# A change to a kernel

A Trainium2 kernel in raw Bass. Each change is traced through the code before it is run; then its result is given, and at the end why.

## The inputs

From the reference program:

~~~python
D_MODEL = 1024
BATCH = 1
SEQ = 1024
DEPTH = 1
GRID_W = 64
CTX_LEN = 256
EPS = 1e-6
POS_BASE = 10000.0
ML_WIDTH = D_MODEL // 2
N_ML_HEADS = 4
ML_HEAD_DIM = ML_WIDTH // N_ML_HEADS
ML_CHUNK = 64
CONV_W = 3
N_ML_GATES = 4 * N_ML_HEADS
GLA_V_WIDTH = D_MODEL - ML_WIDTH
GLA_K_WIDTH = GLA_V_WIDTH // 2
N_GLA_HEADS = 4
GLA_KEY_DIM = GLA_K_WIDTH // N_GLA_HEADS
GLA_VAL_DIM = GLA_V_WIDTH // N_GLA_HEADS
GLA_RANK = 16
GLA_GATE_TAU = 16.0
GLA_CHUNK = 16
N_EXPERTS = 16
EC_FACTOR = 2
D_EXPERT = D_MODEL
OFF_ML_Q = 0
OFF_ML_K = OFF_ML_Q + ML_WIDTH
OFF_ML_V = OFF_ML_K + ML_WIDTH
OFF_ML_O = OFF_ML_V + ML_WIDTH
OFF_ML_G = OFF_ML_O + ML_WIDTH
OFF_GLA_Q = OFF_ML_G + N_ML_GATES
OFF_GLA_K = OFF_GLA_Q + GLA_K_WIDTH
OFF_GLA_V = OFF_GLA_K + GLA_K_WIDTH
OFF_GLA_R = OFF_GLA_V + GLA_V_WIDTH
OFF_GLA_A = OFF_GLA_R + GLA_V_WIDTH
PROJ_WIDTH = OFF_GLA_A + 2 * GLA_RANK
kernel_name = "hybrid_mlstm_gla_ec_moe_prefix_dit"
_drawn_inputs = setup_inputs
def setup_inputs(seed: int = 0) -> dict:
    key = jax.random.key(seed)
    ks = jax.random.split(key, 24)
    D, E, F = D_MODEL, N_EXPERTS, D_EXPERT
    def nrm(k, shape, scale):
        return scale * jax.random.normal(k, shape, jnp.float32)
    gate_base = jnp.repeat(jnp.array([0.0, 3.0, 0.0, 3.0], jnp.float32), N_ML_HEADS)
    return {
        "x": nrm(ks[0], (BATCH, SEQ, D), 1.0),
        "c": nrm(ks[1], (BATCH, D), 1.0),
        "ctx": nrm(ks[2], (BATCH, CTX_LEN, D), 1.0),
        "c_ctx": nrm(ks[3], (D,), 1.0),
        "w_ada": nrm(ks[4], (DEPTH, D, 6 * D), 0.5 * D ** -0.5),
        "b_ada": nrm(ks[5], (DEPTH, 6 * D), 0.02),
        "g_mix_pre": 1.0 + nrm(ks[6], (DEPTH, D), 0.05),
        "g_mix_post": 1.0 + nrm(ks[7], (DEPTH, D), 0.05),
        "g_ffn_pre": 1.0 + nrm(ks[8], (DEPTH, D), 0.05),
        "g_ffn_post": 1.0 + nrm(ks[9], (DEPTH, D), 0.05),
        "w_in": nrm(ks[10], (DEPTH, D, PROJ_WIDTH), D ** -0.5),
        "conv_qk": nrm(ks[11], (DEPTH, CONV_W, 2 * ML_WIDTH), 0.5),
        "b_ml_gates": gate_base + nrm(ks[12], (DEPTH, N_ML_GATES), 0.1),
        "w_gla_a2": nrm(ks[13], (DEPTH, 2, GLA_RANK, GLA_K_WIDTH), GLA_RANK ** -0.5),
        "b_gla_a": nrm(ks[14], (DEPTH, 2, GLA_K_WIDTH), 0.1),
        "g_ml_norm": 1.0 + nrm(ks[15], (DEPTH, ML_WIDTH), 0.05),
        "g_gla_norm": 1.0 + nrm(ks[16], (DEPTH, GLA_V_WIDTH), 0.05),
        "w_out": nrm(ks[17], (DEPTH, D, D), D ** -0.5),
        "w_router": nrm(ks[18], (DEPTH, D, E), D ** -0.5),
        "w_e_gate": nrm(ks[19], (DEPTH, E, D, F), D ** -0.5),
        "w_e_up": nrm(ks[20], (DEPTH, E, D, F), D ** -0.5),
        "w_e_down": nrm(ks[21], (DEPTH, E, F, D), F ** -0.5),
    }
def setup_inputs(seed=0):
    import zlib
    import numpy as np
    out = dict(_drawn_inputs(seed))
    spreads = {}
    factors = {'g_ffn_post': 4.588, 'g_ml_norm': 3.217}
    for name, (base, spread) in spreads.items():
        noise = np.random.default_rng([zlib.crc32(name.encode()), seed]).standard_normal(out[name].shape)
        drawn = base * np.exp(spread * noise) if base else spread * noise
        out[name] = __import__('jax').numpy.asarray(drawn.astype(out[name].dtype))
    for name, factor in factors.items():
        out[name] = (out[name] * factor).astype(out[name].dtype)
    return out
~~~

## The kernel

This version passes the check below. Parts that the changes do not touch are left out, as marked.

~~~python
from contextlib import ExitStack
import numpy as np
import concourse.bass as bass
from concourse import mybir
F32 = mybir.dt.float32
F32R = mybir.dt.float32r
U32 = mybir.dt.uint32
ALU = mybir.AluOpType
ACT = mybir.ActivationFunctionType
AX = mybir.AxisListType
ds = bass.ds
P = 128
D = 1024
SEQ = 1024
CTX = 256
ALL = CTX + SEQ
EPS = 1e-6
GRID_W = 64
POS_BASE = 10000.0
ML_W = 512
NH = 4
HD = 128
GK_W = 256
GV_W = 512
RANK = 16
TAU = 16.0
N_EXP = 16
CAP = 2 * SEQ // N_EXP
F = D
KC = D // P
TC = CTX // P
TL = SEQ // P
TA = TC + TL
UW = 256
OFF_Q, OFF_K, OFF_V, OFF_O, OFF_G = 0, 512, 1024, 1536, 2048
OFF_GQ = OFF_G + 4 * NH
OFF_GK = OFF_GQ + GK_W
OFF_GV = OFF_GK + GK_W
OFF_R = OFF_GV + GV_W
OFF_A = OFF_R + GV_W
# ... lines 41 to 47 left out
NSMALL = _n
COLS = dict(_cols)
ADA_FIRST = list(range(8))
ADA_REST = list(range(8, 24))
IN_UNITS = ["G", "k0", "k1", "q0", "q1", "v0", "v1", "gk", "gq", "gv0", "gv1", "o0", "o1", "r0", "r1"]
STREAM = [("ada", j) for j in ADA_FIRST]
# ... lines 54 to 61 left out
AT = {("in", n): STREAM.index(("in", IN_UNITS.index(n))) for n in IN_UNITS}
AT |= {("ada", j): STREAM.index(("ada", j)) for j in range(24)}
AT |= {("out", j): STREAM.index(("out", j)) for j in range(4)}
PAIRS = {}
# ... lines 66 to 68 left out
TOK_BANKS = 6
BASE = 16512
KB = 1024
AT_SMALL, AT_HT, AT_RING, AT_OUT = BASE, BASE + 13 * KB, BASE + 93 * KB, BASE + 141 * KB
BANK = 512
EV_C0 = 15
ML_T0 = 4
GLA_SCALE = float(GK_W // NH) ** -0.5
LN_HD = 0.5 * float(np.log(HD))
EU = 12
EH = 4
def build(nc, I, out):
    ctx = ExitStack()
    with ctx:
        def at(name, offset, shape, dt=F32):
            return nc.alloc_sbuf_tensor_at(name, shape, dt, offset=offset)
        def sem(name):
            return ctx.enter_context(nc.semaphore(name))
        xn2_dram = nc.dram_tensor("xn2_dram", [SEQ, D], F32).ap()
        acc_dram = nc.dram_tensor("acc_dram", [SEQ, D], F32).ap()
        psum = ctx.enter_context(nc.psum_tensor("psum", [P, 8 * BANK], F32))
        off = [AT_SMALL]
        def small(name, shape, dt=F32):
            t = at(name, off[0], shape, dt)
            off[0] += (int(np.prod(shape[1:])) * 4 + 31) // 32 * 32
            assert off[0] <= AT_HT, off[0] - AT_SMALL
            return t
# ... lines 96 to 99 left out
        modc = small("modc", [P, 6 * KC, 2])
        amix = small("amix", [P, 2, KC])
        cst = small("cst", [P, 3, TA, 2 * NH])
        ssq = small("ssq", [P, 16])
        rstd = small("rstd", [P, 16])
# ... lines 105 to 113 left out
        def col(name):
            a, b = COLS[name]
            return sm[:, a:b]
        h_hi = at("h_hi", AT_HT, [P, KC, ALL], F32R)
        h_lo = at("h_lo", AT_HT + 40 * KB, [P, KC, ALL], F32R)
        raw = [at(f"raw{s}", AT_RING + 8 * KB * s, [P, KC, UW]) for s in range(2)]
        w_hi = [at(f"w_hi{s}", AT_RING + 16 * KB + 8 * KB * s, [P, KC, UW], F32R) for s in range(2)]
        w_lo = [at(f"w_lo{s}", AT_RING + 32 * KB + 8 * KB * s, [P, KC, UW], F32R) for s in range(2)]
        xs = at("xs", AT_OUT, [P, TA, D])
        pos_l = at("pos_l", AT_OUT + 40 * KB, [P, TL, D // 2])
        h32 = at("h32", AT_OUT + 40 * KB, [P, 2, ALL])
        c_st = at("c_st", AT_OUT + 58 * KB, [P, KC, P], F32R)
        c32 = at("c32", AT_OUT + 62 * KB, [P, 2, KC, 2])
        mod_rows = at("mod_rows", AT_OUT + 63 * KB, [P, 2, UW])
        pos_c = at("pos_c", AT_OUT + 56 * KB, [P, D // 2])
        kT = at("kT", AT_OUT, [P, NH, ALL])
        qT = at("qT", AT_OUT + 20 * KB, [P, NH, SEQ])
        rows_na = at("rows_na", AT_OUT + 36 * KB, [P, 2, ALL])
# ... lines 132 to 136 left out
        def ml(name, n):
            return [at(f"{name}{d}", AT_RING + 2 * KB * (2 * n + d), [P, NH, P]) for d in range(2)]
# ... lines 139 to 152 left out
        def stage(j):
            return ht_f[:, KC + j, CTX + 512:ALL]
# ... lines 155 to 160 left out
        def og(t):
            return ht_f[:, KC + t, CTX:CTX + GV_W]
        def gla_bank(d, j, n):
            return psum[:, BANK * (4 * d + j):BANK * (4 * d + j) + n]
# ... lines 165 to 167 left out
        def two_banks(b):
            v = psum[:, b * BANK:(b + 2) * BANK].rearrange("p (b n) -> p b n", b=2)
            return v[:, :, 0:2 * (HD + 1)].rearrange("p b (j e) -> p b j e", j=2)
        kv_ps, num_ps = two_banks(4), two_banks(6)
        modps = psum[:, 7 * BANK:7 * BANK + 12 * KC].rearrange("p (j r) -> p j r", r=2)
        s_small, s_x, s_pos = sem("s_small"), sem("s_x"), sem("s_pos")
        raw_full = [sem("raw_full0"), sem("raw_full1")]
        hi_ready, lo_ready = sem("hi_ready"), sem("lo_ready")
        konst, ones_set = sem("konst"), sem("ones_set")
# ... lines 177 to 179 left out
        ada_rows, ada_evac, ada_cols = sem("ada_rows"), sem("ada_evac"), sem("ada_cols")
        mod1_ready = sem("mod1_ready")
        ssq_done, std_done, xn_ready = sem("ssq_done"), sem("std_done"), sem("xn_ready")
        xt_ready, h32_ready, h_ready, hhi_ready = sem("xt_ready"), sem("h32_ready"), sem("h_ready"), sem("hhi_ready")
# ... lines 184 to 187 left out
        def wait_used(eng, n):
            kind, j = STREAM[n]
            if kind == "ada" and n < 8:
                eng.wait_ge(ada_rows, n + 1)
            elif n <= AT["in", "q1"]:
                eng.wait_ge(tile_mm, 2 * (n - 8) + 2)
            elif kind == "ada":
                eng.wait_ge(ada_rows, j + 1)
            elif kind == "in" and IN_UNITS[j] in ("gk", "gq"):
                eng.wait_ge(tile_mm, 12 if IN_UNITS[j] == "gk" else 14)
            else:
                name = IN_UNITS[j] if kind == "in" else f"out{j}"
                eng.wait_ge(tok_mm, PAIRS[name][0] + PAIRS[name][1])
        def pair_out(eng, p):
            if p < PAIRS["o0"][0]:
                eng.wait_ge(tok_dve if p % 2 else tok_act, p // 2 + 1 if p % 2 == 0 else (p + 1) // 2)
            elif p < PAIRS["r0"][0]:
                eng.wait_ge(tok_dve, 10 + p - PAIRS["o0"][0] + 1)
            elif p < PAIRS["out0"][0]:
                eng.wait_ge(tok_act, 10 + p - PAIRS["r0"][0] + 1)
            else:
                q = p - PAIRS["out0"][0]
                eng.wait_ge(tok_dve if q % 2 else tok_act, 18 + q // 2 + 1)
        def tok_ps(p, r):
            return psum[:, BANK * (p % TOK_BANKS) + UW * r:BANK * (p % TOK_BANKS) + UW * (r + 1)]
        def tokv(p, r):
            return tok_ps(p, r).rearrange("p (h n) -> p h n", n=HD)
# ... lines 215 to 218 left out
        def at_least(eng, s, v):
            if not isinstance(v, int) or v > 0:
                eng.wait_ge(s, v)
        def scan_steps(eng, front, back):
            def args(t):
                i, d = t // 2, t % 2
                if t < ML_T0:
                    return t, None, d, (i if d == 0 else TC - 1 - i)
                return t, t - ML_T0, d, (i if d == 0 else TC + TA - 1 - i)
# ... lines 228 to 242 left out
        def chunk_cols(c):
            return ds(P * c, P)
# ... lines 245 to 304 left out
        def e_ps(b):
            return psum[:, b * BANK:(b + 2) * BANK]
        def quarter(b, q):
            o = BANK * (b + q % 2) + UW * (q // 2)
            return psum[:, o:o + UW]
        block = ctx.enter_context(nc.Block())
        def t_lat(s):
            return psum[:, 2048 * s:2048 * s + SEQ]
        def t_ctx(s):
            return psum[:, 2048 * s + SEQ:2048 * s + ALL]
        def unit_src(kind, j):
            if kind == "ada":
                return I["w_ada"].rearrange("(k p) n -> p k n", p=P)[:, :, UW * j:UW * (j + 1)]
            return I["w_in_units" if kind == "in" else "w_out_units"][j].rearrange("p (k n) -> p k n", k=KC)
        @block.sync
        def _(sp):
            sp.dma_start(sm[:], I["small"]).then_inc(s_small, 16)
            sp.dma_start(xs[:, 0:TC, :], I["ctx"].rearrange("(t p) d -> p t d", p=P)).then_inc(s_x, 16)
            sp.dma_start(xs[:, TC:TA, :], I["x"].rearrange("(t p) d -> p t d", p=P)).then_inc(s_x, 16)
            for half in range(2):
                sp.dma_start(pos_c[64 * half:64 * half + 64, :], I["pos_col"]).then_inc(s_pos, 16)
                sp.dma_start(pos_l[64 * half:64 * half + 64, :, :],
                             I["pos_row"].rearrange("(t h) n -> h t n", h=2)[half].partition_broadcast(64)).then_inc(s_pos, 16)
            def load_unit(n):
                if n >= 2:
                    sp.wait_ge(hi_ready, n - 1)
                    sp.wait_ge(lo_ready, n - 1)
                sp.dma_start(raw[n % 2][:], unit_src(*STREAM[n])).then_inc(raw_full[n % 2], 16)
            for n in range(EV_C0):
                load_unit(n)
            sp.wait_ge(ml_norm, 4)
            for n in range(EV_C0, AT["out", 0]):
# ... lines 337 to 340 left out
            for half in range(2):
                sp.dma_start(pos_c2[64 * half:64 * half + 64, :], I["pos_col"]).then_inc(s_pr, 16)
            sp.wait_ge(yt_mm, KC)
            sp.dma_start(x_res[:], I["x"].rearrange("(t p) d -> p t d", p=P)).then_inc(s_xr, 16)
            sp.wait_ge(hi_ready, len(STREAM))
            sp.wait_ge(lo_ready, len(STREAM))
            for half in range(2):
                sp.dma_start(pos_r2[64 * half:64 * half + 64, :, :],
                             I["pos_row"].rearrange("(t h) n -> h t n", h=2)[half].partition_broadcast(64)).then_inc(s_pr, 16)
            def expert_src(e, u):
                if 4 <= u < 8:
                    c = slice(UW * (u - 4), UW * (u - 3))
                    return I["w_e_up"][ds(e, 1), :, c].rearrange("o (k p) n -> p (o k) n", p=P)
                w = I["w_e_gate"] if u < 4 else I["w_e_down"]
                r = 2 * P * (u % 4)
                return w[ds(e, 1), r:r + 2 * P, :].rearrange("o (k p) n -> p (o k) n", p=P)
            def load_expert_unit(e, u):
                dst = e_raw[u][:].rearrange("p (k n) -> p k n", k=KC if 4 <= u < 8 else 2)
                sp.dma_start(dst, expert_src(e, u)).then_inc(e_full[u], 16)
# ... lines 360 to 366 left out
            sp.wait_ge(zeros_set, 1)
            sp.dma_start(acc_dram.rearrange("(t p) d -> p t d", p=P), zeros[:].unsqueeze(1).to_broadcast([P, TL, D])).then_inc(acc_zeroed, 16)
            sp.wait_ge(lg_mm, TL)
            for u in range(6, EU):
# ... lines 371 to 385 left out
        def _(pool):
            pool.memset(ident[:], 0.0).then_inc(konst, 1)
            pool.memset(mask_add[:], 0.0).then_inc(konst, 1)
            pool.memset(sel_s[:], 0.0).then_inc(konst, 1)
            pool.memset(one_s[:], 0.0).then_inc(konst, 1)
            pool.wait_ge(konst, 4)
            pool.affine_select(out=ident[:], in_=ident[:], compare_op=ALU.not_equal, fill=1.0, base=0,
                               pattern=[[-1, P]], channel_multiplier=1).then_inc(konst, 1)
            pool.affine_select(out=mask_add[:, 0, :], in_=mask_add[:, 0, :], compare_op=ALU.is_ge, fill=-1e30,
                               base=0, pattern=[[1, P]], channel_multiplier=-1).then_inc(konst, 1)
            pool.affine_select(out=mask_add[:, 1, :], in_=mask_add[:, 1, :], compare_op=ALU.is_ge, fill=-1e30,
                               base=0, pattern=[[-1, P]], channel_multiplier=1).then_inc(konst, 1)
            for d in range(2):
                v = sel_s[:, NH * d:NH * d + NH]
                pool.affine_select(out=v, in_=v, compare_op=ALU.not_equal, fill=1.0, base=-32 * d,
                                   pattern=[[-1, NH]], channel_multiplier=1).then_inc(konst, 1)
            v = one_s[:, :]
            pool.affine_select(out=v, in_=v, compare_op=ALU.not_equal, fill=1.0, base=0,
                               pattern=[[-1, 2]], channel_multiplier=1).then_inc(konst, 1)
            pool.wait_ge(konst, 10)
            pool.affine_select(out=v, in_=v, compare_op=ALU.not_equal, fill=1.0, base=-2,
                               pattern=[[-1, 2]], channel_multiplier=1).then_inc(konst, 1)
            pool.wait_ge(stat_ready, 1)
            pool.wait_ge(tok_mm, 10)
            pool.wait_ge(konst, 11)
            pool.memset(ml_c[:], 0.0).then_inc(ml_zero, 1)
            pool.memset(h_ml[:], 0.0).then_inc(ml_zero, 1)
            pool.memset(sel_r[:], 0.0).then_inc(ml_zero, 1)
            pool.wait_ge(ml_zero, 3)
            for d in range(2):
                v = sel_r[:, NH * d:NH * d + NH, :]
                pool.affine_select(out=v, in_=v, compare_op=ALU.not_equal, fill=1.0, base=-32 * d,
                                   pattern=[[-1, NH], [0, P]], channel_multiplier=1).then_inc(ml_zero, 1)
            pool.wait_ge(conv_act, 8)
            def stage_k(t, l, d, c):
                at_least(pool, kt_mm, t - 1)
                pool.tensor_copy(ml_ks[d][:], kT[:, :, chunk_cols(c)]).then_inc(kst_ready, 1)
# ... lines 423 to 425 left out
            pool.memset(ht_f[:, KC:2 * KC, CTX:CTX + GV_W], 0.0)
            pool.memset(ht_f[:, KC:KC + 2, CTX + 512:ALL], 0.0).then_inc(zero_g, 1)
            pool.wait_ge(s_xr, 16)
            pool.wait_ge(s_pr, 64)
            pool.tensor_tensor(x_res[:, :, 0:D // 2], x_res[:, :, 0:D // 2], pos_r2[:], ALU.add).then_inc(pos_added, 1)
            pool.tensor_tensor(x_res[:, :, D // 2:D], x_res[:, :, D // 2:D],
                               pos_c2[:].unsqueeze(1).to_broadcast([P, TL, D // 2]), ALU.add).then_inc(pos_added, 1)
            pool.wait_ge(x1_ready, TL)
            pool.memset(zeros[:], 0.0).then_inc(zeros_set, 1)
            def gather(e, copied, n):
                pool.tensor_copy(tok_g[:], tokens[:, ds(e, 1)]).then_inc(copied, 1)
                pool.wait_ge(h2_stored, 16 * TL)
                pool.wait_ge(copied, n)
                pool.indirect_dma_start(x_tok[:], None, xn2_dram, bass.IndirectOffsetOnAxis(ap=tok_g[:, 0:1], axis=0)).then_inc(gathered, 16)
            def scatter(e):
                pool.wait_ge(y_free, e + 2)
                pool.tensor_copy(tok_s[:], tokens[:, ds(e, 1)]).then_inc(tok_s_ok, 1)
                pool.wait_ge(acc_zeroed, 16)
                pool.wait_ge(tok_s_ok, e + 1)
                pool.indirect_dma_start(acc_dram, bass.IndirectOffsetOnAxis(ap=tok_s[:, 0:1], axis=0), y_exp[:], None,
                                        compute_op=ALU.add).then_inc(scattered, 16)
                pool.wait_ge(scattered, 16 * e + 16)
                pool.nop().then_inc(y_taken, 1)
# ... lines 449 to 457 left out
        def _(act):
            n_act = [0]
            def act_link(ins):
                n_act[0] += 1
                ins.then_inc(act_seq, 1)
                act.wait_ge(act_seq, n_act[0])
            def split_hi(n):
                act.wait_ge(raw_full[n % 2], 16 * (n // 2 + 1))
                if n >= 2:
                    wait_used(act, n - 2)
                act.activation(w_hi[n % 2][:], raw[n % 2][:], ACT.Copy).then_inc(hi_ready, 1)
            act.wait_ge(s_small, 16)
            cc = col("c").rearrange("p (k r) -> p k r", k=KC)
            act.activation(c32[:, 0, :, :], cc, ACT.Silu).then_inc(c_silu, 1)
            act.wait_ge(s_x, 32)
            act.wait_ge(xn_ready, 1)
            for t in range(TA):
                if t >= 2:
                    act.wait_ge(ssq_done, t - 1)
                act.activation(psum[:, 2048 + D * (t % 2):2048 + D * (t % 2 + 1)], xs[:, t, :], ACT.Square,
                               accum_out=ssq[:, t:t + 1]).then_inc(ssq_done, 1)
            act.wait_ge(ssq_done, TA + 1)
            act.activation(rstd[:, 0:TA], ssq[:, 0:TA], ACT.Sqrt).then_inc(std_done, 1)
            def ada_evac_rows(n):
                act.wait_ge(ada_rows, n + 1)
                if n >= 2:
                    act.wait_ge(ada_cols, n - 1)
                act.activation(mod_rows[:, n % 2, :], psum[:, BANK * (n % 2):BANK * (n % 2) + UW], ACT.Copy).then_inc(ada_evac, 1)
            for n in range(8):
                split_hi(n)
                if n:
                    ada_evac_rows(n - 1)
            ada_evac_rows(7)
            split_hi(8)
            act.wait_ge(mod1_ready, 1)
            for k in range(KC):
                act.wait_ge(xt_ready, k + 1)
                if k >= 2:
                    act.wait_ge(h_ready, k - 1)
                s = k % 2
                act.activation(h32[:, s, 0:CTX], t_ctx(s), ACT.Identity, bias=modc[:, k, 1:2],
                               scale=amix[:, 1, k:k + 1])
                act.activation(h32[:, s, CTX:ALL], t_lat(s), ACT.Identity, bias=modc[:, k, 0:1],
                               scale=amix[:, 0, k:k + 1]).then_inc(h32_ready, 1)
                act.wait_ge(h32_ready, k + 1)
                act.activation(h_hi[:, k, :], h32[:, s, :], ACT.Copy).then_inc(hhi_ready, 1)
            def conv_first(i, part, h, has_ctx):
                dst, j = (kT, NH + h) if part else (qT, h)
                act.wait_ge(tile_mm, i + 1)
                w = col("conv")[:, 2 * NH + j:2 * NH + j + 1]
                s = i % 2
                if part:
                    act.activation(dst[:, h, 0:CTX], t_ctx(s), ACT.Copy, scale=w)
                    act.activation(dst[:, h, CTX:ALL], t_lat(s), ACT.Copy, scale=w).then_inc(conv_mid, 1)
                else:
                    act.activation(dst[:, h, :], t_lat(s), ACT.Copy, scale=w).then_inc(conv_mid, 1)
            def conv_silu(i, part, h):
                act.wait_ge(conv_free, i - 1)
                v = (kT if part else qT)[:, h, :]
                act.activation(v, v, ACT.Silu).then_inc(conv_act, 1)
            split_hi(9)
            for t in range(2):
                act.wait_ge(tile_mm, t + 1)
                dst = gate_rows if t == 0 else row_f
                act.activation(dst[:, 0:CTX], t_ctx(t), ACT.Identity, bias=col("b_gates")[:, t:t + 1])
                act.activation(dst[:, CTX:ALL], t_lat(t), ACT.Identity, bias=col("b_gates")[:, t:t + 1]).then_inc(g_free, 1)
            split_hi(10)
            act.wait_ge(g_free, 2)
            act_link(act.activation(row_a[:], row_f[:], ACT.Abs))
            act_link(act.activation(row_a[:], row_a[:], ACT.Exp, scale=-1.0))
            act.activation(row_a[:], row_a[:], ACT.Ln, bias=1.0).then_inc(row_act, 1)
            conv_first(2, 1, 0, True)
            conv_first(3, 1, 1, True)
            act.wait_ge(row_dve, 1)
            act.activation(rows_na[:, 1, :], rows_na[:, 1, :], ACT.Exp).then_inc(row_act, 1)
            act.activation(row_f[:], row_f[:], ACT.Exp).then_inc(row_act, 1)
            act.activation(row_m[:], row_m[:], ACT.Exp, scale=-1.0, bias=ln_hd[:, 0:1]).then_inc(row_act, 1)
            split_hi(11)
            conv_silu(2, 1, 0)
# ... lines 537 to 561 left out
            def ml_front(t, l, d, c):
                act.wait_ge(kt_mm, t + 1)
                at_least(act, kv_mm, t - 1)
                for h in range(NH):
                    i = act.activation(ml_kh[d][:, h, :], kt_ps[:, h, :], ACT.Copy,
                                       scale=cst[:, 1, ds(c, 1), NH * d + h])
                i.then_inc(kh_ready, 1)
                if l is not None:
                    act.wait_ge(d_ready, l + 1)
                    act.activation(ml_w[d][:], ml_w[d][:], ACT.Exp).then_inc(w_ready, 1)
# ... lines 572 to 578 left out
            def small_ada(n):
                kind, j = STREAM[n]
                if kind == "ada":
                    act.wait_ge(ada_rows, j + 1)
                    act.wait_ge(ada_cols, j - 1)
                    act.activation(mod_rows[:, j % 2, :], psum[:, 6 * BANK:6 * BANK + UW], ACT.Copy).then_inc(ada_evac, 1)
# ... lines 585 to 641 left out
            def b_of(dp, l, c):
                return b_ctx[:, dp, chunk_cols(c)] if l is None else ht_f[:, dp, chunk_cols(c)]
# ... lines 644 to 660 left out
            def gla_back(t, l, d, c):
                act.wait_ge(gkv_mm, t + 1)
                for i in range(2):
                    v = gla_bank(d, 2, 4 * HD)[:, 2 * HD * i:2 * HD * (i + 1)]
                    x = act.activation(v, v, ACT.Copy, scale=gcol[:, 4, 2 * d + i, ds(c, 1)])
                x.then_inc(kvs_ready, 1)
# ... lines 667 to 678 left out
            def y_pair(u, q):
                p = PAIRS["out0"][0] + 4 * u + q
                src = psum[:, BANK * (p % TOK_BANKS):BANK * (p % TOK_BANKS + 1)].rearrange("p (r n) -> p r n", r=2)
                return p, src, y_out[:, 2 * q:2 * q + 2, UW * u:UW * (u + 1)]
# ... lines 683 to 713 left out
            def e_split_hi(e, u):
                act.wait_ge(e_full[u], 16 * e + 16)
                act.wait_ge(w_used, EU * e + u + 1)
                act.activation(e_hi[u % EH][:], e_raw[u][:], ACT.Copy).then_inc(e_hi_ok, 1)
            def xt_hi_part(e):
                act.wait_ge(xt_mm, e + 1)
                act.activation(xt_hi[:].rearrange("p k n -> p (k n)"), e_ps(6), ACT.Copy).then_inc(xt_hi_ok, 1)
            def hd_hi_part(e, q):
                act.wait_ge(hd_mm, 4 * e + q + 1)
                act.activation(hd_hi[:, 2 * q:2 * q + 2, :], quarter(0, q).rearrange("p (k n) -> p k n", k=2), ACT.Copy).then_inc(hd_hi_ok, 1)
            def e_split_his(e, units):
                for u in units:
                    e_split_hi(e, u)
            def expert_act(e, last):
# ... lines 728 to 742 left out
                act.wait_ge(y_taken, e + 1)
                act.activation(y_exp[:], e_ps(4), ACT.Copy, scale=gates[:, ds(e, 1)]).then_inc(y_free, 1)
                if not last:
                    e_split_his(e + 1, range(3, 7))
# ... lines 747 to 755 left out
            for j in range(4):
                act.wait_ge(acc_full[j], 16)
                for t in (2 * j, 2 * j + 1):
                    at_least(act, a_ssq, 4 * (j - 1) + 4)
                    act.activation(e_ps(4 + 2 * (t % 2)), acc[:, t, :], ACT.Square, accum_out=ssq[:, t:t + 1]).then_inc(a_ssq, 1)
                act.wait_ge(a_ssq, 4 * j + 3)
                act.activation(rstd[:, 2 * j:2 * j + 2], ssq[:, 2 * j:2 * j + 2], ACT.Sqrt).then_inc(a_ssq, 1)
        @block.vector
        def _(dve):
            n_dve = [0]
            def link(ins):
                n_dve[0] += 1
                ins.then_inc(dve_seq, 1)
                dve.wait_ge(dve_seq, n_dve[0])
            def split_lo(n):
                dve.wait_ge(hi_ready, n + 1)
                dve.tensor_tensor(w_lo[n % 2][:], raw[n % 2][:], w_hi[n % 2][:], ALU.subtract).then_inc(lo_ready, 1)
            link(dve.memset(c_st[:].bitcast(F32), 0.0))
            link(dve.memset(zero_r[:], 0.0))
            dve.wait_ge(c_silu, 1)
            link(dve.tensor_copy(c_st[:, :, 0:2], c32[:, 0, :, :]))
            dve.tensor_tensor(c_st[:, :, 2:4], c32[:, 0, :, :], c_st[:, :, 0:2], ALU.subtract).then_inc(c_ready, 1)
            dve.wait_ge(s_x, 32)
            dve.wait_ge(s_pos, 64)
            dve.tensor_tensor(xs[:, TC:TA, 0:D // 2], xs[:, TC:TA, 0:D // 2], pos_l[:], ALU.add)
            dve.tensor_tensor(xs[:, TC:TA, D // 2:D], xs[:, TC:TA, D // 2:D],
                              pos_c[:].unsqueeze(1).to_broadcast([P, TL, D // 2]), ALU.add).then_inc(xn_ready, 1)
            dve.memset(ln_hd[:], LN_HD).then_inc(ones_set, 1)
            dve.wait_ge(ssq_done, TA)
            dve.tensor_scalar(ssq[:, 0:TA], ssq[:, 0:TA], 1.0 / D, EPS, ALU.mult, ALU.add).then_inc(ssq_done, 1)
            dve.wait_ge(std_done, 1)
            link(dve.reciprocal(rstd[:, 0:TA], rstd[:, 0:TA]))
            for t in range(TA):
                dve.tensor_scalar(xs[:, t, :], xs[:, t, :], rstd[:, t:t + 1], None, ALU.mult).then_inc(xn_ready, 1)
            for n in range(8):
                split_lo(n)
            dve.wait_ge(ada_cols, 8)
            b = col("b_ada")[:, 0:2 * KC].unsqueeze(2).to_broadcast([P, 2 * KC, 2])
            link(dve.tensor_tensor(modc[:, 0:2 * KC, :], modps[:, 0:2 * KC, :], b, ALU.add))
            for r in range(2):
                i = dve.scalar_tensor_tensor(amix[:, r, :], modc[:, KC:2 * KC, r], 1.0, col("g_mix_pre"), ALU.add, ALU.mult)
            i.then_inc(mod1_ready, 1)
            split_lo(8)
            for k in range(KC):
                dve.wait_ge(hhi_ready, k + 1)
                dve.tensor_tensor(h_lo[:, k, :], h32[:, k % 2, :], h_hi[:, k, :], ALU.subtract).then_inc(h_ready, 1)
            split_lo(9)
            link(dve.memset(row_b[:], 0.0))
            link(dve.memset(row_m[:], 0.0))
# ... lines 805 to 1025 left out
            def make_diag(dst, q):
                dve.tensor_tensor(dst[:], ident[:].unsqueeze(1).to_broadcast([P, KC, P]),
                                  vec_c[:, q, :].unsqueeze(2).to_broadcast([P, KC, P]), ALU.mult).then_inc(diag_ready, 1)
# ... lines 1029 to 1095 left out
            def e_split_lo(e, u):
                dve.wait_ge(e_hi_ok, EU * e + u + 1)
                dve.tensor_tensor(e_lo[u][:], e_raw[u][:], e_hi[u % EH][:], ALU.subtract).then_inc(e_lo_ok, 1)
            def xt_lo_part(e):
                dve.wait_ge(xt_hi_ok, e + 1)
                dve.tensor_tensor(xt_lo[:].rearrange("p k n -> p (k n)"), e_ps(6), xt_hi[:].rearrange("p k n -> p (k n)"),
                                  ALU.subtract).then_inc(xt_ok, 1)
            def hid_part(e, q):
                if q == 0:
                    dve.wait_ge(sg_ok, e + 1)
                dve.wait_ge(w_used, EU * e + 4 + q + 1 + EH)
                h = hid[:, UW * q:UW * (q + 1)]
                dve.tensor_tensor(h, h, quarter(2, q), ALU.mult).then_inc(hid_ok, 1)
            def hd_lo_part(e, q):
                dve.wait_ge(hd_hi_ok, 4 * e + q + 1)
                dve.tensor_tensor(hd_lo[:, 2 * q:2 * q + 2, :], quarter(0, q).rearrange("p (k n) -> p k n", k=2),
                                  hd_hi[:, 2 * q:2 * q + 2, :], ALU.subtract).then_inc(hd_ok, 1)
            def e_split_los(e, units):
                for u in units:
                    e_split_lo(e, u)
# ... lines 1116 to 1139 left out
            for j in range(4):
                pr = slice(2 * j, 2 * j + 2)
                dve.wait_ge(a_ssq, 4 * j + 2)
                dve.tensor_scalar(ssq[:, pr], ssq[:, pr], 1.0 / D, EPS, ALU.mult, ALU.add).then_inc(a_ssq, 1)
                dve.wait_ge(a_ssq, 4 * j + 4)
                link(dve.reciprocal(rstd[:, pr], rstd[:, pr]))
                for t in (2 * j, 2 * j + 1):
                    dve.scalar_tensor_tensor(acc[:, t, :], acc[:, t, :], rstd[:, t:t + 1], row_g2[:], ALU.mult, ALU.mult).then_inc(o_mid, 1)
                for t in (2 * j, 2 * j + 1):
                    dve.wait_ge(o_mid, t + 1)
                    dve.tensor_tensor(x_res[:, t, :], x_res[:, t, :], acc[:, t, :], ALU.add).then_inc(o_ready, 1)
        @block.tensor
        def _(pe):
            def unit_ready(n):
                pe.wait_ge(hi_ready, n + 1)
                pe.wait_ge(lo_ready, n + 1)
            pe.wait_ge(c_ready, 1)
            def ada_to_cols(n):
                pe.wait_ge(ada_evac, n + 1)
                for j in range(2):
                    i = pe.matmul(modps[:, 2 * n + j, :], mod_rows[:, n % 2, P * j:P * (j + 1)], one_s[:],
                                  start=True, stop=True)
                i.then_inc(ada_cols, 1)
            pe.wait_ge(konst, 11)
            for n in range(8):
                unit_ready(n)
                if n >= 2:
                    pe.wait_ge(ada_evac, n - 1)
                o = psum[:, BANK * (n % 2):BANK * (n % 2) + UW]
                for k in range(KC):
                    pe.matmul(o, c_st[:, k, :], w_hi[n % 2][:, k, :], start=k == 0, stop=False)
                for k in range(KC):
                    i = pe.matmul(o, c_st[:, k, :], w_lo[n % 2][:, k, :], start=False, stop=k == KC - 1)
                i.then_inc(ada_rows, 1)
                if n:
                    ada_to_cols(n - 1)
            ada_to_cols(7)
            pe.wait_ge(xn_ready, 1 + TA)
            for k in range(KC):
                if k >= 2:
                    pe.wait_ge(h32_ready, k - 1)
                s = k % 2
                for t in range(TA):
                    o = t_ctx(s)[:, P * t:P * (t + 1)] if t < TC else t_lat(s)[:, P * (t - TC):P * (t - TC + 1)]
                    i = pe.transpose(o, xs[:, t, P * k:P * (k + 1)], ident[:])
                i.then_inc(xt_ready, 1)
            pe.wait_ge(h_ready, KC)
            def t_tile(i, n, j, has_ctx):
                s, m = i % 2, n % 2
                c = slice(P * j, P * (j + 1))
                for k in range(KC):
                    for w, h in ((w_hi, h_hi), (w_hi, h_lo), (w_lo, h_hi)):
                        a, z = k == 0 and w is w_hi and h is h_hi, k == KC - 1 and w is w_lo
                        for q in range(2):
                            last = pe.matmul(t_lat(s)[:, BANK * q:BANK * (q + 1)], w[m][:, k, c],
                                             h[:, k, CTX + BANK * q:CTX + BANK * (q + 1)], start=a, stop=z)
                        if has_ctx:
                            last = pe.matmul(t_ctx(s), w[m][:, k, c], h[:, k, 0:CTX], start=a, stop=z)
                return last
            def t_unit(n, i0, has_ctx, free):
                unit_ready(n)
                for j in range(2):
                    if free is not None:
                        pe.wait_ge(free, i0 + j - 1 - (2 if free is conv_free else 0))
                    last = t_tile(i0 + j, n, j, has_ctx)
                    if j == 0:
                        last.then_inc(tile_mm, 1)
                last.then_inc(tile_mm, 1)
# ... lines 1208 to 1309 left out
            def gla_front(t, l, d, c):
                pe.wait_ge(gx_ready, t + 1)
                if l is not None:
                    at_least(pe, a_ready, l - 1)
                    for i in range(2):
                        x = pe.matmul(gla_bank(d, 0, 512)[:, 2 * P * i:2 * P * (i + 1)], kx[d][:, i, :],
                                      qz[d][:, i, :, :], start=True, stop=True)
                    x.then_inc(gst_mm, 1)
                at_least(pe, gkh_ready, t - 1)
                for i in range(2):
                    x = pe.transpose(gla_bank(d, 1, 2 * P)[:, P * i:P * (i + 1)], kx[d][:, i, :], ident[:])
                x.then_inc(gkt_mm, 1)
# ... lines 1322 to 1353 left out
            def row_product(q, d):
                pe.wait_ge(diag_ready, q + 1)
                at_least(pe, rowb_ready, q)
                for b in range(2):
                    i = pe.matmul(psum[:, (6 + b) * BANK:(7 + b) * BANK], ones_m[:], d[:, 4 * b:4 * b + 4, :], start=True, stop=True)
                i.then_inc(row_mm, 1)
# ... lines 1360 to 1367 left out
            def logits(t):
                pe.wait_ge(h2t_ready, t + 1)
                for k in range(KC):
                    i = pe.matmul(psum[:, 2 * BANK + N_EXP * t:2 * BANK + N_EXP * (t + 1)], h2t[:, k, P * t:P * (t + 1)], w_r[:, k, :],
                                  start=k == 0, stop=k == KC - 1)
                i.then_inc(lg_mm, 1)
# ... lines 1374 to 1409 left out
            def x_transposes(e):
                pe.wait_ge(gathered, 16 * e + 16)
                for k in range(KC):
                    i = pe.transpose(e_ps(6)[:, P * k:P * (k + 1)], x_tok[:, P * k:P * (k + 1)], ident[:])
                i.then_inc(xt_mm, 1)
            def hid_transposes(e, q):
                pe.wait_ge(hid_ok, 4 * e + q + 1)
                for j in range(2):
                    c = UW * q + P * j
                    i = pe.transpose(quarter(0, q)[:, P * j:P * (j + 1)], hid[:, c:c + P], ident[:])
                i.then_inc(hd_mm, 1)
# ... lines 1421 to 1442 left out
    def cols(v):
        return v.reshape(-1, P).T
# ... lines 1445 to 1477 left out
def pos_tables():
    quarter = D // 4
    freq = np.power(np.float32(POS_BASE), -np.arange(quarter, dtype=np.float32) / np.float32(quarter)).astype(np.float32)
    r = np.arange(SEQ // GRID_W, dtype=np.float32)[:, None] * freq
    c = np.arange(GRID_W, dtype=np.float32)[:, None] * freq
    return (np.concatenate([np.sin(r), np.cos(r)], -1).astype(np.float32),
            np.concatenate([np.sin(c), np.cos(c)], -1).astype(np.float32))
def arrays_of(inputs):
    a = {k: np.asarray(v) for k, v in inputs.items()}
    w_in_units, w_out_units = unit_arrays(a)
    pos_row, pos_col = pos_tables()
    return {
        "x": np.ascontiguousarray(a["x"][0]), "ctx": np.ascontiguousarray(a["ctx"][0]),
        "small": small_array(a), "w_ada": np.ascontiguousarray(a["w_ada"][0]),
        "w_in_units": w_in_units, "w_out_units": w_out_units, "pos_row": pos_row, "pos_col": pos_col,
        "w_e_gate": np.ascontiguousarray(a["w_e_gate"][0]), "w_e_up": np.ascontiguousarray(a["w_e_up"][0]),
        "w_e_down": np.ascontiguousarray(a["w_e_down"][0]),
    }
def kernel(**inputs):
    import concourse.bacc as bacc
    from concourse.bass_utils import run_bass_kernel_spmd
    nc = bacc.Bacc("TRN2", target_bir_lowering=False, num_devices=1)
    arrays = arrays_of(inputs)
    I = {n: nc.dram_tensor(n, a.shape, mybir.dt.from_np(a.dtype), kind="ExternalInput").ap() for n, a in arrays.items()}
    out = nc.dram_tensor("out", [SEQ, D], F32, kind="ExternalOutput").ap()
    build(nc, I, out)
    r = run_bass_kernel_spmd(nc, [arrays], core_ids=[0])
    return r.results[0]["out"].reshape(1, SEQ, D)
~~~

## The check

Each version is built for the chip and then run in the instruction-level simulator with its race detector on. The run must end, and the outputs must be finite and agree with the reference within bounds. A version can fail by a data race, a semaphore race, a deadlock, NaN or inf, wrong values, a read of memory that it has not written, or a refusal by the build. The simulator fills memory that was never written with NaN and refuses most reads of bytes that still belong to an earlier tile.

## Change 1, to the kernel above

~~~diff
--- before.py
+++ after.py
@@ -75,6 +75,7 @@
 ML_T0 = 4
 GLA_SCALE = float(GK_W // NH) ** -0.5
 LN_HD = 0.5 * float(np.log(HD))
+ACT_SCALED = 4
 EU = 12
 EH = 4
 def build(nc, I, out):
@@ -120,12 +121,14 @@
         w_hi = [at(f"w_hi{s}", AT_RING + 16 * KB + 8 * KB * s, [P, KC, UW], F32R) for s in range(2)]
         w_lo = [at(f"w_lo{s}", AT_RING + 32 * KB + 8 * KB * s, [P, KC, UW], F32R) for s in range(2)]
         xs = at("xs", AT_OUT, [P, TA, D])
-        pos_l = at("pos_l", AT_OUT + 40 * KB, [P, TL, D // 2])
+        ada_raw = [at(f"ada_raw{n}", AT_HT + 8 * KB * n, [P, KC, UW]) for n in range(8)]
         h32 = at("h32", AT_OUT + 40 * KB, [P, 2, ALL])
         c_st = at("c_st", AT_OUT + 58 * KB, [P, KC, P], F32R)
         c32 = at("c32", AT_OUT + 62 * KB, [P, 2, KC, 2])
         mod_rows = at("mod_rows", AT_OUT + 63 * KB, [P, 2, UW])
-        pos_c = at("pos_c", AT_OUT + 56 * KB, [P, D // 2])
+        pos_c = at("pos_c", AT_HT + 64 * KB, [P, D // 2])
+        pos_r = at("pos_r", AT_HT + 66 * KB, [P, D // 2])
+        grid_sel = at("grid_sel", AT_HT + 68 * KB, [P, TL, 2, GRID_W])
         kT = at("kT", AT_OUT, [P, NH, ALL])
         qT = at("qT", AT_OUT + 20 * KB, [P, NH, SEQ])
         rows_na = at("rows_na", AT_OUT + 36 * KB, [P, 2, ALL])
@@ -170,7 +173,10 @@
             return v[:, :, 0:2 * (HD + 1)].rearrange("p b (j e) -> p b j e", j=2)
         kv_ps, num_ps = two_banks(4), two_banks(6)
         modps = psum[:, 7 * BANK:7 * BANK + 12 * KC].rearrange("p (j r) -> p j r", r=2)
-        s_small, s_x, s_pos = sem("s_small"), sem("s_x"), sem("s_pos")
+        s_small, s_ctx, s_pos = sem("s_small"), sem("s_ctx"), sem("s_pos")
+        s_x = [sem(f"s_x{j}") for j in range(4)]
+        ada_full = [sem(f"ada_full{n}") for n in range(8)]
+        grid_ok, pos_mm, scaled = sem("grid_ok"), sem("pos_mm"), sem("scaled")
         raw_full = [sem("raw_full0"), sem("raw_full1")]
         hi_ready, lo_ready = sem("hi_ready"), sem("lo_ready")
         konst, ones_set = sem("konst"), sem("ones_set")
@@ -312,6 +318,9 @@
             return psum[:, 2048 * s:2048 * s + SEQ]
         def t_ctx(s):
             return psum[:, 2048 * s + SEQ:2048 * s + ALL]
+        def ada_ps(n):
+            o = 3 * BANK if n % 2 == 0 else 7 * BANK + UW
+            return psum[:, o:o + UW]
         def unit_src(kind, j):
             if kind == "ada":
                 return I["w_ada"].rearrange("(k p) n -> p k n", p=P)[:, :, UW * j:UW * (j + 1)]
@@ -319,18 +328,24 @@
         @block.sync
         def _(sp):
             sp.dma_start(sm[:], I["small"]).then_inc(s_small, 16)
-            sp.dma_start(xs[:, 0:TC, :], I["ctx"].rearrange("(t p) d -> p t d", p=P)).then_inc(s_x, 16)
-            sp.dma_start(xs[:, TC:TA, :], I["x"].rearrange("(t p) d -> p t d", p=P)).then_inc(s_x, 16)
+            sp.dma_start(pos_r[0:SEQ // GRID_W, :], I["pos_row"]).then_inc(s_pos, 16)
             for half in range(2):
                 sp.dma_start(pos_c[64 * half:64 * half + 64, :], I["pos_col"]).then_inc(s_pos, 16)
-                sp.dma_start(pos_l[64 * half:64 * half + 64, :, :],
-                             I["pos_row"].rearrange("(t h) n -> h t n", h=2)[half].partition_broadcast(64)).then_inc(s_pos, 16)
+            def load_ada(n):
+                sp.dma_start(ada_raw[n][:], unit_src("ada", n)).then_inc(ada_full[n], 16)
+            load_ada(0)
+            sp.dma_start(xs[:, 0:TC, :], I["ctx"].rearrange("(t p) d -> p t d", p=P)).then_inc(s_ctx, 16)
+            for j in range(4):
+                sp.dma_start(xs[:, TC + 2 * j:TC + 2 * j + 2, :],
+                             I["x"][2 * P * j:2 * P * (j + 1), :].rearrange("(t p) d -> p t d", p=P)).then_inc(s_x[j], 16)
+            for n in range(1, 8):
+                load_ada(n)
             def load_unit(n):
-                if n >= 2:
+                if n >= 10:
                     sp.wait_ge(hi_ready, n - 1)
                     sp.wait_ge(lo_ready, n - 1)
                 sp.dma_start(raw[n % 2][:], unit_src(*STREAM[n])).then_inc(raw_full[n % 2], 16)
-            for n in range(EV_C0):
+            for n in range(8, EV_C0):
                 load_unit(n)
             sp.wait_ge(ml_norm, 4)
             for n in range(EV_C0, AT["out", 0]):
@@ -399,6 +414,11 @@
                 v = sel_s[:, NH * d:NH * d + NH]
                 pool.affine_select(out=v, in_=v, compare_op=ALU.not_equal, fill=1.0, base=-32 * d,
                                    pattern=[[-1, NH]], channel_multiplier=1).then_inc(konst, 1)
+            pool.memset(grid_sel[:], 0.0).then_inc(grid_ok, 1)
+            pool.wait_ge(grid_ok, 1)
+            v = grid_sel[:].rearrange("p t h w -> p (t h) w")
+            pool.affine_select(out=v, in_=v, compare_op=ALU.not_equal, fill=1.0, base=0,
+                               pattern=[[-1, 2 * TL], [0, GRID_W]], channel_multiplier=1).then_inc(grid_ok, 1)
             v = one_s[:, :]
             pool.affine_select(out=v, in_=v, compare_op=ALU.not_equal, fill=1.0, base=0,
                                pattern=[[-1, 2]], channel_multiplier=1).then_inc(konst, 1)
@@ -462,45 +482,54 @@
                 ins.then_inc(act_seq, 1)
                 act.wait_ge(act_seq, n_act[0])
             def split_hi(n):
-                act.wait_ge(raw_full[n % 2], 16 * (n // 2 + 1))
+                if n < 8:
+                    act.wait_ge(ada_full[n], 16)
+                    src = ada_raw[n]
+                else:
+                    act.wait_ge(raw_full[n % 2], 16 * (n // 2 - 3))
+                    src = raw[n % 2]
                 if n >= 2:
                     wait_used(act, n - 2)
-                act.activation(w_hi[n % 2][:], raw[n % 2][:], ACT.Copy).then_inc(hi_ready, 1)
+                act.activation(w_hi[n % 2][:], src[:], ACT.Copy).then_inc(hi_ready, 1)
             act.wait_ge(s_small, 16)
             cc = col("c").rearrange("p (k r) -> p k r", k=KC)
             act.activation(c32[:, 0, :, :], cc, ACT.Silu).then_inc(c_silu, 1)
-            act.wait_ge(s_x, 32)
-            act.wait_ge(xn_ready, 1)
+            split_hi(0)
             for t in range(TA):
+                if t < TC:
+                    act.wait_ge(s_ctx, 16)
+                else:
+                    act.wait_ge(xn_ready, t - TC + 1)
                 if t >= 2:
                     act.wait_ge(ssq_done, t - 1)
-                act.activation(psum[:, 2048 + D * (t % 2):2048 + D * (t % 2 + 1)], xs[:, t, :], ACT.Square,
-                               accum_out=ssq[:, t:t + 1]).then_inc(ssq_done, 1)
+                act.activation(h32[:, t % 2, 0:D], xs[:, t, :], ACT.Square, accum_out=ssq[:, t:t + 1]).then_inc(ssq_done, 1)
+            split_hi(1)
             act.wait_ge(ssq_done, TA + 1)
             act.activation(rstd[:, 0:TA], ssq[:, 0:TA], ACT.Sqrt).then_inc(std_done, 1)
             def ada_evac_rows(n):
                 act.wait_ge(ada_rows, n + 1)
                 if n >= 2:
                     act.wait_ge(ada_cols, n - 1)
-                act.activation(mod_rows[:, n % 2, :], psum[:, BANK * (n % 2):BANK * (n % 2) + UW], ACT.Copy).then_inc(ada_evac, 1)
-            for n in range(8):
+                act.activation(mod_rows[:, n % 2, :], ada_ps(n), ACT.Copy).then_inc(ada_evac, 1)
+            for n in range(2, 8):
+                ada_evac_rows(n - 2)
                 split_hi(n)
-                if n:
-                    ada_evac_rows(n - 1)
+                if n == 2:
+                    act.wait_ge(scaled, 1)
+                    for t in range(TA - ACT_SCALED, TA):
+                        act.activation(xs[:, t, :], xs[:, t, :], ACT.Copy, scale=rstd[:, t:t + 1]).then_inc(scaled, 1)
+            ada_evac_rows(6)
             ada_evac_rows(7)
-            split_hi(8)
             act.wait_ge(mod1_ready, 1)
             for k in range(KC):
                 act.wait_ge(xt_ready, k + 1)
-                if k >= 2:
-                    act.wait_ge(h_ready, k - 1)
                 s = k % 2
-                act.activation(h32[:, s, 0:CTX], t_ctx(s), ACT.Identity, bias=modc[:, k, 1:2],
+                act.activation(h_hi[:, k, 0:CTX], t_ctx(s), ACT.Identity, bias=modc[:, k, 1:2],
                                scale=amix[:, 1, k:k + 1])
-                act.activation(h32[:, s, CTX:ALL], t_lat(s), ACT.Identity, bias=modc[:, k, 0:1],
-                               scale=amix[:, 0, k:k + 1]).then_inc(h32_ready, 1)
-                act.wait_ge(h32_ready, k + 1)
-                act.activation(h_hi[:, k, :], h32[:, s, :], ACT.Copy).then_inc(hhi_ready, 1)
+                act.activation(h_hi[:, k, CTX:ALL], t_lat(s), ACT.Identity, bias=modc[:, k, 0:1],
+                               scale=amix[:, 0, k:k + 1]).then_inc(hhi_ready, 1)
+                if k == 2:
+                    split_hi(8)
             def conv_first(i, part, h, has_ctx):
                 dst, j = (kT, NH + h) if part else (qT, h)
                 act.wait_ge(tile_mm, i + 1)
@@ -769,25 +798,31 @@
                 dve.wait_ge(dve_seq, n_dve[0])
             def split_lo(n):
                 dve.wait_ge(hi_ready, n + 1)
-                dve.tensor_tensor(w_lo[n % 2][:], raw[n % 2][:], w_hi[n % 2][:], ALU.subtract).then_inc(lo_ready, 1)
+                dve.tensor_tensor(w_lo[n % 2][:], (ada_raw[n] if n < 8 else raw[n % 2])[:], w_hi[n % 2][:],
+                                  ALU.subtract).then_inc(lo_ready, 1)
             link(dve.memset(c_st[:].bitcast(F32), 0.0))
             link(dve.memset(zero_r[:], 0.0))
             dve.wait_ge(c_silu, 1)
             link(dve.tensor_copy(c_st[:, :, 0:2], c32[:, 0, :, :]))
             dve.tensor_tensor(c_st[:, :, 2:4], c32[:, 0, :, :], c_st[:, :, 0:2], ALU.subtract).then_inc(c_ready, 1)
-            dve.wait_ge(s_x, 32)
-            dve.wait_ge(s_pos, 64)
-            dve.tensor_tensor(xs[:, TC:TA, 0:D // 2], xs[:, TC:TA, 0:D // 2], pos_l[:], ALU.add)
-            dve.tensor_tensor(xs[:, TC:TA, D // 2:D], xs[:, TC:TA, D // 2:D],
-                              pos_c[:].unsqueeze(1).to_broadcast([P, TL, D // 2]), ALU.add).then_inc(xn_ready, 1)
+            split_lo(0)
+            for t in range(TL):
+                dve.wait_ge(s_x[t // 2], 16)
+                dve.wait_ge(s_pos, 48)
+                dve.wait_ge(pos_mm, t + 1)
+                v = xs[:, TC + t, :]
+                dve.tensor_tensor(v[:, 0:D // 2], v[:, 0:D // 2], psum[:, BANK * (t % 2):BANK * (t % 2 + 1)], ALU.add)
+                dve.tensor_tensor(v[:, D // 2:D], v[:, D // 2:D], pos_c[:], ALU.add).then_inc(xn_ready, 1)
             dve.memset(ln_hd[:], LN_HD).then_inc(ones_set, 1)
             dve.wait_ge(ssq_done, TA)
             dve.tensor_scalar(ssq[:, 0:TA], ssq[:, 0:TA], 1.0 / D, EPS, ALU.mult, ALU.add).then_inc(ssq_done, 1)
+            split_lo(1)
             dve.wait_ge(std_done, 1)
-            link(dve.reciprocal(rstd[:, 0:TA], rstd[:, 0:TA]))
-            for t in range(TA):
-                dve.tensor_scalar(xs[:, t, :], xs[:, t, :], rstd[:, t:t + 1], None, ALU.mult).then_inc(xn_ready, 1)
-            for n in range(8):
+            dve.reciprocal(rstd[:, 0:TA], rstd[:, 0:TA]).then_inc(scaled, 1)
+            dve.wait_ge(scaled, 1)
+            for t in range(TA - ACT_SCALED):
+                dve.tensor_scalar(xs[:, t, :], xs[:, t, :], rstd[:, t:t + 1], None, ALU.mult).then_inc(scaled, 1)
+            for n in range(2, 8):
                 split_lo(n)
             dve.wait_ge(ada_cols, 8)
             b = col("b_ada")[:, 0:2 * KC].unsqueeze(2).to_broadcast([P, 2 * KC, 2])
@@ -795,10 +830,18 @@
             for r in range(2):
                 i = dve.scalar_tensor_tensor(amix[:, r, :], modc[:, KC:2 * KC, r], 1.0, col("g_mix_pre"), ALU.add, ALU.mult)
             i.then_inc(mod1_ready, 1)
-            split_lo(8)
             for k in range(KC):
                 dve.wait_ge(hhi_ready, k + 1)
-                dve.tensor_tensor(h_lo[:, k, :], h32[:, k % 2, :], h_hi[:, k, :], ALU.subtract).then_inc(h_ready, 1)
+                s = k % 2
+                dve.scalar_tensor_tensor(h32[:, s, 0:CTX], t_ctx(s), amix[:, 1, k:k + 1], h_hi[:, k, 0:CTX],
+                                         ALU.mult, ALU.subtract)
+                dve.scalar_tensor_tensor(h32[:, s, CTX:ALL], t_lat(s), amix[:, 0, k:k + 1], h_hi[:, k, CTX:ALL],
+                                         ALU.mult, ALU.subtract).then_inc(h32_ready, 1)
+                dve.wait_ge(h32_ready, k + 1)
+                dve.tensor_scalar(h_lo[:, k, 0:CTX], h32[:, s, 0:CTX], modc[:, k, 1:2], None, ALU.add)
+                dve.tensor_scalar(h_lo[:, k, CTX:ALL], h32[:, s, CTX:ALL], modc[:, k, 0:1], None, ALU.add).then_inc(h_ready, 1)
+                if k == 3:
+                    split_lo(8)
             split_lo(9)
             link(dve.memset(row_b[:], 0.0))
             link(dve.memset(row_m[:], 0.0))
@@ -1160,29 +1203,43 @@
                     i = pe.matmul(modps[:, 2 * n + j, :], mod_rows[:, n % 2, P * j:P * (j + 1)], one_s[:],
                                   start=True, stop=True)
                 i.then_inc(ada_cols, 1)
-            pe.wait_ge(konst, 11)
-            for n in range(8):
+            def ada_unit(n):
                 unit_ready(n)
                 if n >= 2:
                     pe.wait_ge(ada_evac, n - 1)
-                o = psum[:, BANK * (n % 2):BANK * (n % 2) + UW]
                 for k in range(KC):
-                    pe.matmul(o, c_st[:, k, :], w_hi[n % 2][:, k, :], start=k == 0, stop=False)
+                    pe.matmul(ada_ps(n), c_st[:, k, :], w_hi[n % 2][:, k, :], start=k == 0, stop=False)
                 for k in range(KC):
-                    i = pe.matmul(o, c_st[:, k, :], w_lo[n % 2][:, k, :], start=False, stop=k == KC - 1)
+                    i = pe.matmul(ada_ps(n), c_st[:, k, :], w_lo[n % 2][:, k, :], start=False, stop=k == KC - 1)
                 i.then_inc(ada_rows, 1)
-                if n:
-                    ada_to_cols(n - 1)
-            ada_to_cols(7)
-            pe.wait_ge(xn_ready, 1 + TA)
-            for k in range(KC):
+            def x_block(k):
+                s = k % 2
                 if k >= 2:
                     pe.wait_ge(h32_ready, k - 1)
-                s = k % 2
                 for t in range(TA):
                     o = t_ctx(s)[:, P * t:P * (t + 1)] if t < TC else t_lat(s)[:, P * (t - TC):P * (t - TC + 1)]
                     i = pe.transpose(o, xs[:, t, P * k:P * (k + 1)], ident[:])
                 i.then_inc(xt_ready, 1)
+            pe.wait_ge(konst, 11)
+            ada_unit(0)
+            pe.wait_ge(grid_ok, 2)
+            pe.wait_ge(s_pos, 48)
+            rows = slice(0, SEQ // GRID_W)
+            for t in range(TL):
+                if t >= 2:
+                    pe.wait_ge(xn_ready, t - 1)
+                pe.matmul(psum[:, BANK * (t % 2):BANK * (t % 2 + 1)], grid_sel[rows, t, :, :], pos_r[rows, :],
+                          start=True, stop=True).then_inc(pos_mm, 1)
+            for n in range(1, 8):
+                ada_unit(n)
+                ada_to_cols(n - 1)
+                if n == 5:
+                    pe.wait_ge(scaled, 1 + TA)
+                    x_block(0)
+                    x_block(1)
+            ada_to_cols(7)
+            for k in range(2, KC):
+                x_block(k)
             pe.wait_ge(h_ready, KC)
             def t_tile(i, n, j, has_ctx):
                 s, m = i % 2, n % 2
~~~

### Trace

1. The diff in order.
- `ACT_SCALED = 4` is new.
- SBUF: `pos_l` goes; `ada_raw[0..7]`, `pos_c`, `pos_r` and `grid_sel` are placed in the `h_hi`/`h_lo` area.
- Semaphores: `s_ctx`, `s_x[4]`, `ada_full[8]`, `grid_ok`, `pos_mm`, `scaled`.
- `ada_ps(n)`: bank 3 for even n, upper half of bank 7 for odd n.
- SP: new load order; units 0..7 go to `ada_raw`, `load_unit` starts at 8.
- Pool: builds `grid_sel`.
- ACT: splits from `ada_raw`; squares go to `h32`; four of the scalings; writes `h_hi` directly.
- DVE: per-tile position add from PSUM, six scalings, `h_lo` in two passes through `h32`.
- PE: `ada_unit`, position matmuls in banks 0 and 1, `x_block(0)` and `x_block(1)` inside the ada loop.

2. Space. `ada_raw` takes AT_HT+0..64 KB, `pos_c` 64..66, `pos_r` 66..68, and `grid_sel` is 8\*2\*64\*4 = 4096 B, so 68..72 of 80 KB. `h32` is 2\*1280\*4 = 10 KB at AT_OUT+40..50; `xs` ends at 40, `c_st` starts at 58. No two live ranges among these meet.

3. Is `ada_raw` overwritten while still read? The first `h_hi` write follows `mod1_ready`, which follows `ada_cols >= 8`, hence all eight `ada_rows`, hence `lo_ready >= 8` through `unit_ready`. The DVE writes `h_lo` after `hhi_ready`, later still. `pos_r` and `grid_sel` were last read by PE matmuls whose `pos_mm` the DVE waited for. Ordered.

4. Position values. `affine_select` puts 1.0 where partition p equals the (t h) index. For t = 3 the stationary [16, 128] picks row 6 for output partitions 0..63 and row 7 for 64..127. That matches the old broadcast of `(t h) n`. `s_pos` gets three increments of 16 = 48 and every wait asks for 48. Rows 0..15 of `pos_r` are all that is read. Pool order: memset, wait `grid_ok` 1, select to 2; PE waits 2. `konst` still reaches 4+1+2+2+1 = 10, then 11.

5. Position bank reuse. t = 0 uses bank 0, t = 1 bank 1, t = 2 waits `xn_ready >= 1`, the DVE's second add of tile 0. t = 7 waits 6. `x_block(0)` writes banks 0..2 after `scaled >= 11`, behind all these reads. The DVE add takes one PSUM and one SBUF input, which is legal.

6. `scaled`. The reciprocal gives 1, DVE tiles 0..5 give 6, ACT tiles 6..9 give 4: total 11 = `1 + TA`. The waits at 1 can only be met by the reciprocal, since both other sources come after it. ACT's square of each tile precedes scaling through `ssq_done >= 10`. No ambiguity.

7. Squares. Slot t%2 of `h32`, D = 1024 of 1280 columns. Tile 0 waits `s_ctx`; tile 2 waits `xn_ready >= 1`; tile 9 waits 8. `ssq_done` reaches 10, the DVE makes 11, ACT waits 11. The DVE first writes `h32` much later. Fine.

8. Does anything cycle? PE unit 0 needs `split_hi(0)` and `split_lo(0)`, both ahead of the position work. The DVE then needs `pos_mm`, PE needs `xn_ready` two behind. ACT `split_hi(1)` follows the squares; `split_hi(2)` needs `ada_rows >= 1`. PE at n = 5 waits 11 on `scaled`, whose ACT part sits in the n = 2 trip. `split_hi(8)` sits after k = 2; `split_lo(8)` sits after k = 3 and needs `hi_ready` 9. `raw_full[0]` for n = 8 is 16\*(4-3) = 16, for n = 10 it is 32; loads from 10 wait hi and lo 9. Every wait has a supplier.

9. The k loop. PE k = 2 waits `h32_ready >= 1`, the DVE's second PSUM read of slot 0, which came after `hhi_ready >= 1`, ACT's read. So ACT on banks 4..6 and the DVE on banks 0..2 never share. `h_lo = (x*a - h_hi) + b` is algebraically the old remainder, apart from small rounding. `h_ready` totals 8.

10. Ada rows. Even n: bank 3, n+2 waits `ada_evac >= n+1`. Odd n: bank 7 columns 256..511; `modps` is bank 7 columns 0..95. Does a `start=True` of `ada_to_cols` break an open group? PE issues `ada_unit(n)` complete, then `ada_to_cols(n-1)`; matmuls complete in program order, and cleared bits leave the data. Values survive.

11. Can PE write bank 7 while ACT reads it? ACT's `ada_evac_rows(7)` reads bank 7 after `ada_rows >= 8` and `ada_cols >= 6`. PE after `ada_unit(7)` runs `ada_to_cols(6)`: wait `ada_evac >= 7`, then two matmuls into `modps`, bank 7, all 128 partitions. ACT's evacuation 6 stands directly in front of evacuation 7, and PE unit 7 still needs the DVE's `split_lo(7)`. So `ada_evac` can be 7 already when `ada_rows` becomes 8. That increment then releases ACT's read while PE goes straight to its `modps` writes. ACT asks for `ada_cols` 6, but `ada_to_cols(6)` raises it to 7; nothing orders the pair.

12. Other odd trips. n = 1: evacuation 1 has no `ada_cols` wait, and `ada_to_cols(0)` needs only `ada_evac` 1. n = 3: the read waits `ada_cols` 2, while `ada_to_cols(2)` gives 3. These are unordered too, though a split stands between on ACT. The Trainium skill's PSUM page says two engines in the same bank and quadrant collide even at disjoint columns, with an error rather than a stall. In the old code, rows stood in banks 0 and 1 and `modps` alone in bank 7, so this sharing is new.

13. Weighing. Bytes are disjoint, so values would be right if only byte overlap counted; steps 2 to 10 close. The bank 7 pair at n = 7 is unordered and released by a single event, so a bank-level check should meet it first. The doubt is whether the detector works per bank for disjoint columns. Forecast: a PSUM bank conflict between ACT's read of `ada_ps(7)` or an earlier odd unit and PE's `modps` writes.

Verdict before the run: it fails with a data race (chance of passing: 42 in 100).

### Result

The version failed with a data race.

~~~text
PsumBankConflict: PSUM bank conflict (core 0): Activation READ(psum) and the earlier PE WRITE(psum) both use PSUM bank 7, partitions 0-31, and nothing orders them: the earlier instruction is PE instruction #42 and engine Activation is only synchronized with PE instructions through #40.
Prior Instruction I-3308 :  PE Matmult out=[dt.float32@psum_set+3586:[[4096, 128], [1, 2]]] in=[dt.float32@one_s_64_set:[[2, 128], [1, 2]], dt.float32@mod_rows_87_set+128:[[512, 128], [1, 128]]] start_tensor_calc=True stop_tensor_calc=True tile_size=(128, 128) tile_position=(0, 0)  update:S[ada_cols]++1
Current Instruction I-665 : ACT Activation wait:S[ada_rows]>=2 out=[dt.float32@mod_rows_87_set+256:[[512, 128], [1, 256]]] in=[dt.float32@psum_set+3840:[[4096, 128], [1, 256]], 0, 1, 0] func=ActivationFunctionType.Copy  update:S[ada_evac]++1
~~~

## Trying a fix

Step 12 found this for n = 1: `ada_to_cols(0)` writes `modps` at psum+3586, ACT evacuates `ada_ps(1)` at psum+3840. PE #40 ends unit 1; #42 lies beyond it. Odd rows can go to a bank apart from `modps`; bank 6 works if `x_block(1)` waits for evacuation 5.

~~~diff
--- before.py
+++ after.py
@@ -320,5 +320,5 @@
             return psum[:, 2048 * s + SEQ:2048 * s + ALL]
         def ada_ps(n):
-            o = 3 * BANK if n % 2 == 0 else 7 * BANK + UW
+            o = 3 * BANK if n % 2 == 0 else 6 * BANK + UW
             return psum[:, o:o + UW]
         def unit_src(kind, j):
@@ -1237,4 +1237,5 @@
                     pe.wait_ge(scaled, 1 + TA)
                     x_block(0)
+                    pe.wait_ge(ada_evac, 6)
                     x_block(1)
             ada_to_cols(7)
~~~

Odd rows take bank 6, columns 256..511, beside `t_ctx(1)` in 0..255. The new wait orders evacuation 5 before `x_block(1)`; evacuation 5 needs only `ada_rows` 6 and `ada_cols` 4, both already supplied, so nothing cycles. Unit 7 clears bits but leaves the transposed data. Evacuation 7 precedes `x_block(3)` through `ada_to_cols(7)`. A second fault in the long `h_lo` rewrite or a left-out line is the remaining risk, and it looks small. Chance of passing: 84 in 100.

The patched version passed the check.

The pass confirms that the bank 7 conflict is gone. It tested both hunks together, and no chip ran the patched version. The patch cures the fault and keeps two row buffers, but gives up overlap of `x_block(1)` with evacuation 5. "evacuation 5 needs only" omits ACT's queue: `split_hi(6)` stands before it, needing `ada_full[6]` and `ada_rows` 5. Another cure, not run, would leave the odd rows in bank 7 and, for odd n, let `ada_to_cols(n - 1)` wait for evacuation n, that is for `ada_evac` n + 1.

## Why change 1 failed

The deciding rule, in the message and the Trainium skill's PSUM page, is that two engines may not use one bank and quadrant at once. Before change 1, ACT's squares of odd tiles also wrote bank 7, ordered before the column matmuls through `ada_evac`. On a chip (not run), the page measured TensorE write against ScalarE read as `PSUM_COLLISION`, status 1004, with wrong data read. Overlap depends on timing; the pair is likely closest at n = 7, where no split stands between ACT's evacuations 6 and 7.

The trace in hindsight. Step 12 reached the reported pair; it also gave the bank rule. Step 11 found the same fault at unit 7, and its counts (`ada_evac` 7, `ada_cols` 6) hold. Step 12's "`modps` alone in bank 7" is too strong for the old code, whose squares of odd tiles wrote bank 7 too; they were ordered before `modps`, so the sharing between rows and `modps` is still new.

Step 13 is false in expecting a bank-level check to meet the pair at n = 7 "first": the message names the pair at n = 1.

The other recounted numbers hold: `scaled` 11, `ssq_done` 11, `s_pos` 48, `konst` 10 then 11, `raw_full[0]` 16 and 32. The failing run settles the doubt whether the check works per bank at disjoint columns: it does. The pass of the patched version shows no second fault behind it. No deciding step rested on left-out lines.

To carry over. When a PSUM buffer moves into the spare columns of a bank that is already in use, check that any two accesses of that bank by different engines in one quadrant are ordered, whichever columns they touch, starting with the first trips, where `if n >= 2` drops a wait.
